# A change to a kernel

A Trainium2 kernel in Tile. Each change is traced through the code before it is run; then its result is given, and at the end why.

## The inputs

From the reference program:

~~~python
D_MODEL = 1024
BATCH = 1
SEQ = 512
DEPTH = 1
EPS = 1e-6
GLA_HEADS = 4
GLA_HDK = 48
GLA_HDV = 96
GLA_DK = GLA_HEADS * GLA_HDK
GLA_DV = GLA_HEADS * GLA_HDV
GLA_LR = 16
GLA_TAU = 16.0
GLA_CHUNK = 64
SB_HEADS = 6
SB_HD = 64
SB_W = SB_HEADS * SB_HD
SB_BLOCK = 128
POOL_WINDOWS = (2, 4, 8, 16)
POOL_GROUPS = 4
POOL_GC = 64
POOL_W = POOL_GROUPS * POOL_GC
POOL_MAX = 16
D_MIX = GLA_DV + SB_W + POOL_W
PROJ_SIZES = (GLA_DK, GLA_DK, GLA_DV, GLA_DV, GLA_LR, SB_W, SB_W, SB_W, POOL_W)
D_PROJ = GLA_DK * 2 + GLA_DV * 2 + GLA_LR + SB_W * 3 + POOL_W
MOE_GROUPS = 4
MOE_EPG = 8
N_EXPERTS = MOE_GROUPS * MOE_EPG
MOE_TOPK = 2
D_EXPERT = 256
PLE_DIM = 256
kernel_name = "hybrid_gla_stickbreak_pool_hmoe"
_drawn_inputs = setup_inputs
def setup_inputs(seed: int = 0) -> dict:
    key = jax.random.key(seed)
    ks = jax.random.split(key, 24)
    L, D = DEPTH, D_MODEL
    nrm = lambda k, shape, s: jax.random.normal(k, shape, jnp.float32) * s
    gain = lambda k, shape: 1.0 + 0.02 * jax.random.normal(k, shape, jnp.float32)
    return {
        "x": nrm(ks[0], (BATCH, SEQ, D), 1.0),
        "p": nrm(ks[1], (DEPTH, BATCH, SEQ, PLE_DIM), 1.0),
        "norm1_g": gain(ks[2], (L, D)),
        "w_in": nrm(ks[3], (L, D, D_PROJ), D ** -0.5),
        "gla_w_lr2": nrm(ks[4], (L, GLA_LR, GLA_DK), GLA_LR ** -0.5),
        "gla_b_lr": nrm(ks[5], (L, GLA_DK), 0.1),
        "gla_norm_g": gain(ks[6], (L, GLA_HDV)),
        "pool_w": nrm(ks[7], (L, POOL_GROUPS, POOL_GC, POOL_GC), POOL_GC ** -0.5),
        "pool_scale": gain(ks[8], (L, POOL_W)),
        "w_out": nrm(ks[9], (L, D_MIX, D), D_MIX ** -0.5),
        "norm2_g": gain(ks[10], (L, D)),
        "router_group_w": nrm(ks[11], (L, D, MOE_GROUPS), D ** -0.5),
        "router_group_b": nrm(ks[12], (L, MOE_GROUPS), 0.01),
        "router_exp_w": nrm(ks[13], (L, D, N_EXPERTS), D ** -0.5),
        "router_exp_b": nrm(ks[14], (L, N_EXPERTS), 0.01),
        "exp_w_gate": nrm(ks[15], (L, N_EXPERTS, D, D_EXPERT), D ** -0.5),
        "exp_w_up": nrm(ks[16], (L, N_EXPERTS, D, D_EXPERT), D ** -0.5),
        "exp_w_down": nrm(ks[17], (L, N_EXPERTS, D_EXPERT, D), D_EXPERT ** -0.5),
        "ple_norm_g": gain(ks[18], (L, D)),
        "ple_gate_w": nrm(ks[19], (L, D, D), D ** -0.5),
        "ple_gate_b": nrm(ks[20], (L, D), 0.01),
        "ple_proj_w": nrm(ks[21], (L, PLE_DIM, D), PLE_DIM ** -0.5),
        "final_norm_g": gain(ks[22], (D,)),
    }
def setup_inputs(seed=0):
    import zlib
    import numpy as np
    out = dict(_drawn_inputs(seed))
    spreads = {}
    factors = {'gla_norm_g': 14.157,
     'pool_scale': 11.63,
     'router_group_b': 8.0,
     'router_exp_b': 18.707,
     'ple_norm_g': 64.0,
     'ple_gate_b': 64.0,
     'final_norm_g': 8.01,
     'norm2_g': 4.388}
    for name, (base, spread) in spreads.items():
        noise = np.random.default_rng([zlib.crc32(name.encode()), seed]).standard_normal(out[name].shape)
        drawn = base * np.exp(spread * noise) if base else spread * noise
        out[name] = __import__('jax').numpy.asarray(drawn.astype(out[name].dtype))
    for name, factor in factors.items():
        out[name] = (out[name] * factor).astype(out[name].dtype)
    return out
~~~

## The kernel

This version passes the check below. Parts that the changes do not touch are left out, as marked.

~~~python
from contextlib import ExitStack, nullcontext
import concourse.bass as bass
import concourse.tile as tile
from concourse import mybir
from concourse._compat import with_exitstack
F32 = mybir.dt.float32
F32R = mybir.dt.float32r
BF = mybir.dt.bfloat16
I32 = mybir.dt.int32
U32 = mybir.dt.uint32
U8 = mybir.dt.uint8
AF = mybir.ActivationFunctionType
ALU = mybir.AluOpType
PSUM = bass.MemoryType.PSUM
P = 128
S = 512
D = 1024
NT = S // P
KC = D // P
EPS = 1e-6
NWP = 5
WO_EARLY = (4, 5, 6, 7)
WO_LATE = (3, 0, 1, 2)
ON_POOL = (0, 3, 7)
W_IN = (384, 400, 384, 384, 256, 384, 384)
FILL = (8, 3, 0, 1, 0, 1, 0, 1, 0, 1, 1, 1, 4, 2, 2, 2, 9)
PLE = (2, 1, 2, 2, 1, 2)
AHEAD = 3
NR, NL = 4, 9
CAP = 64
def bcast(ap, parts=P):
    return bass.AP(tensor=ap.tensor, offset=ap.offset, ap=[[0, parts]] + [list(a) for a in ap.ap])
class Banks:
    USES = {"pj": (0, 1, 2), "z": (3, 4, 5, 6), "po": (7,),
            "pe": (0, 1, 2), "gu": (0, 1), "dn": (2, 3), "sc": (4, 5), "s4": (4, 5, 2, 3), "pg": (0, 1, 2, 3),
            "xt": (6,), "ht": (7,)}
    def __init__(self, pool):
        self.pool, self.n = pool, {}
    def __call__(self, name, use):
        i = self.n[use] = self.n.get(use, -1) + 1
        banks = self.USES[use]
        return self.pool.tile([P, 512], F32, name=name, tag=f"b{banks[i % len(banks)]}")
def rsqrt_cols(nc, pool, ms, n, tag, K):
    r = pool.tile([P, n], F32, name=tag, tag=tag, bufs=2)
    nc.gpsimd.tensor_tensor(r, ms, K["mhalf"][:, :n], ALU.pow)
    return r
def split(nc, h, l, src):
    nc.scalar.activation(h, src, AF.Copy)
    nc.vector.tensor_tensor(l, src, h.bitcast(F32), ALU.subtract)
def out_proj(nc, K, mixh, mixl, hf, t, ks):
    p = K["ps"]("po", "pj")
    n = 0
    ts_, hs = slice(t * P, (t + 1) * P), slice(hf * 512, hf * 512 + 512)
    for i, k in enumerate(ks):
        for a, b in ((mixh, 0), (mixh, 1), (mixl, 0)):
            nc.tensor.matmul(p, a[k][:, ts_], K["wo"][k][:, b, hs], start=(n == 0), stop=(n == 3 * len(ks) - 1))
            n += 1
        if i < len(ks) - 1:
            yield
    y = K["h1"][t][:, hs]
    nc.vector.tensor_tensor(y, y, p, ALU.add)
    yield
def mixers(ctx, tc, A, K, dbg):
    nc = tc.nc
    V, SC, PE, G = nc.vector, nc.scalar, nc.tensor, nc.gpsimd
    ident, mix, ps = K["ident"], K["mix"], K["ps"]
    sv = mix.tile([P, NT, 512], F32, name="sv", tag="m0")[:, :, :384]
    chunk = {}
    for i, js in ((3, (2, 3)), (1, (4, 5)), (2, (6, 7))):
        m = mix.tile([P, len(js), 2, S], F32R, name="mx", tag=f"m{i}")
# ... lines 71 to 75 left out
    pp = pctx.enter_context(tc.tile_pool(name="proj", bufs=1, side="left"))
    gectx = ExitStack()
    ge = gectx.enter_context(tc.tile_pool(name="ge", bufs=1, side="right"))
    gqT = ge.tile([P, 2, S], F32, name="gqT")
    gkT = ge.tile([P, 2, S], F32, name="gkT")
    gv = ge.tile([P, NT, 384], F32, name="gv")
    gs = ge.tile([P, NT, 384], F32, name="gs")
    sp = ge.tile([P, NT, 256], F32, name="sp")
    ntri = ge.tile([P, P], F32R, name="ntri")
    nones = ge.tile([P, P], F32R, name="nones")
    cum = ge.tile([P, P], F32R, name="cum")
    mask = ge.tile([P, 64], F32, name="mask")
    wlr2 = ge.tile([P, 256], F32, name="wlr2")
    wpool = ge.tile([P, 2, P], F32, name="wpool")
    pcol = ge.tile([P, 5], F32, name="pcol")
    pcorr = ge.tile([P, 2, 16], F32, name="pcorr")
    gng = ge.tile([P, 384], F32, name="gng")
    sbctx = ExitStack()
    sb = sbctx.enter_context(tc.tile_pool(name="sb", bufs=1, side="right"))
    half = lambda name: sb.tile([P, 16 + S], F32, name=name, tag="half", bufs=4)
    sqk = {}
    skl = K["eu"].tile([P, 3, S], F32R, name="skl", tag="u7")
    en = [0]
    def e_tile():
        n, en[0] = en[0] % 6, en[0] + 1
        return (gs, gv)[n // 3].rearrange("p t n -> p (t n)")[:, 512 * (n % 3):512 * (n % 3) + 512]
    def pj():
        return ps("pj", "pj")
    def pz():
        return ps("z", "z")
    xh = [pp.tile([P, S], F32R, name=f"xh{i}") for i in range(KC)]
    xl = [pp.tile([P, S], F32R, name=f"xl{i}") for i in range(KC)]
    g1 = pp.tile([P, KC], F32, name="g1")
    nc.scalar.dma_start(g1, A["norm1_g"])
    wp = []
    def load_w(upto):
        with tc.high_priority() if len(wp) > 3 else nullcontext():
            while len(wp) < min(upto, 28):
                j, k0 = len(wp) // 4, 2 * (len(wp) % 4)
                raw = pp.tile([P, 2, 400], F32, name="wraw", tag="wraw", bufs=3)[:, :, :W_IN[j]]
                nc.sync.dma_start(raw, A["w_in"][j][:, k0:k0 + 2, :W_IN[j]])
                w = pp.tile([P, 2, 2, 400], F32R, name="wp", tag="wp", bufs=NWP)[:, :, :, :W_IN[j]]
                split(nc, w[:, 0], w[:, 1], raw)
                wp.append(w)
    def piece(j, k):
        load_w(4 * j + k // 2 + NWP)
        w = wp[4 * j + k // 2]
        return w[:, 0, k % 2], w[:, 1, k % 2]
    xr = []
    for k in range(KC):
        tag, n = ("half", 4) if k < 7 else ("a", 2)
        xr.append(e_tile() if k < 3 else sb.tile([P, S], F32, name="xr", tag=tag, bufs=n))
        ld = nc.sync.dma_start(xr[k], A["xT"][k])
        if k % 2 == 0:
            load_w(k // 2 + 1)
        SC.activation(xh[k], xr[k], AF.Copy, scale=g1[:, k:k + 1])
        V.scalar_tensor_tensor(xl[k], xr[k], g1[:, k:k + 1], xh[k].bitcast(F32), ALU.mult, ALU.subtract)
    for k in range(KC):
        SC.activation(xr[k], xr[k], AF.Square)
        if k > 1:
            (G if k % 2 else V).tensor_tensor(xr[k % 2], xr[k % 2], xr[k], ALU.add)
    V.tensor_tensor(xr[0], xr[0], xr[1], ALU.add)
    with tc.issue_after(ld.ins):
        nc.sync.dma_start(ident, A["ident"])
        tri = sb.tile([P, 1280], F32, name="tri", tag="tl", bufs=2)[:, :256]
# ... lines 141 to 147 left out
    onec = pp.tile([P, 1], F32, name="onec")
    V.memset(onec, 1.0)
    ms = pp.tile([P, NT], F32, name="ms")
    rs = pp.tile([P, NT], F32, name="rs")
    R = pp.tile([P, S], F32, name="R")
    def warm(n):
        z = K["eu"].tile([P, 512], BF, name="zero", tag="u6")
        V.memset(z, 0.0)
        p = pj()
        for _ in range(n):
            PE.matmul(p, z[:, :P], z, start=True, stop=True)
    def rms_cols():
        pm = ps("pm", "po")
        for t in range(NT):
            PE.matmul(pm[:, t:t + 1], xr[0][:, t * P:(t + 1) * P], onec, start=True, stop=True)
        V.tensor_scalar(ms, pm[:, :NT], 1.0 / D, EPS, ALU.mult, ALU.add)
        G.tensor_tensor(rs, ms, K["mhalf"][:, :NT], ALU.pow)
    def rms_row():
        pr = ps("pr", "po")
        for t in range(NT):
            PE.transpose(pr[:, t * P:(t + 1) * P], rs[:, t:t + 1].to_broadcast([P, P]), ident)
        SC.activation(R, pr, AF.Copy)
    def proj_T(j, blocks, at={}):
        p = [pj() for _ in blocks]
# ... lines 172 to 179 left out
        def rest():
            for (_, out, scale), q in zip(blocks, p):
                if isinstance(out, list):
                    for i, o in enumerate(out):
                        V.tensor_tensor(o, q[64 * i:64 * i + 64], R[64 * i:64 * i + 64], ALU.mult)
                elif scale is None:
                    V.tensor_tensor(out, q, R, ALU.mult)
                else:
                    V.scalar_tensor_tensor(out, q, scale, R, ALU.mult, ALU.mult)
        return rest
    def proj_tok(j, out, at={}, lr=None):
        p = [pz() if j == 1 else pj() for _ in range(3)] + [ps("po", "po") if j == 6 else pz()]
        n = 0
        for k in range(KC):
# ... lines 194 to 199 left out
        for t in range(NT):
            SC.activation(out[:, t, :], p[t][:, :384], AF.Copy, scale=rs[:, t:t + 1])
            if lr is not None:
                SC.activation(lr[:, t, :16], p[t][:, 384:400], AF.Copy, scale=rs[:, t:t + 1])
    off = {2: 0, 3: 256, 1: 384, 0: 768}
    def sb_head(h, out):
        c, i0 = h // 2, h % 2
        own = slice(64 * i0, 64 * i0 + 64)
        q, kk, kl = sqk[c][:, i0], sqk[c][:, 2 + i0], skl[own, c]
        th = sb.tile([P, 1280], F32R, name="th", tag="th", bufs=2)
        tl = sb.tile([P, 1280], F32R, name="tl", tag="tl", bufs=2)
        a = out[i0] = sb.tile([P, 1280], F32, name="a", tag="a", bufs=2)
        below = None
        def parts(o, n, t):
            V.tensor_copy(th[:, o:o + n], t[:, :n])
            V.tensor_tensor(tl[:, o:o + n], t[:, :n], th[:, o:o + n].bitcast(F32), ALU.subtract)
        for blocks in ((2, 3), (1,), (0,)):
            z = ps("z", "z")
# ... lines 218 to 232 left out
            SC.activation(e[:, :n], e[:, :n], AF.Ln, bias=1.0)
            V.scalar_tensor_tensor(tt[:, :n], z[:, :n], 0.0, e[:, :n], ALU.max, ALU.add)
            for b in blocks:
                o = off[b] - base
# ... lines 237 to 246 left out
            if b > 0:
                t = tt[:, P:S - b * P]
                V.tensor_tensor(t, t, tt[:, 2 * P:3 * P] if below is None else below, ALU.add)
                parts(base + P, S - b * P - P, t)
                below = tt[:, :S - b * P]
# ... lines 252 to 256 left out
    def sb_pair(c):
# ... lines 258 to 262 left out
        for b in range(NT):
            for i in range(2):
                a, h = aa[i], 2 * c + i
                PE.matmul(po[64 * i:64 * i + 64, b * P:], sv[:, b, 64 * h:64 * h + 64],
                          a[:, off[b]:off[b] + S - b * P], start=(b == 0), stop=(b == NT - 1),
                          skip_group_check=True)
        SC.activation(mixh[3 + c], po, AF.Copy)
        V.tensor_tensor(mixl[3 + c], po, mixh[3 + c].bitcast(F32), ALU.subtract)
    def pool_mix(c, u):
        w = [sb.tile([P, 1280], F32, name="pw", tag=("a", "tl")[c], bufs=2)[:, :16 + S] for _ in range(2)]
        cur = u
        steps = (1, 2) if c == 0 else (1, 2, 4, 8)
        for i, d in enumerate(steps):
            nxt = w[i % 2]
            lo = 64 if i == len(steps) - 1 else 0
            if lo:
                V.tensor_copy(nxt[:64, :], cur[:64, :])
# ... lines 280 to 282 left out
        V.tensor_tensor(cur[:, 16:32], cur[:, 16:32], pcorr[:, c, :], ALU.mult)
        V.scalar_tensor_tensor(cur[:, 16:], cur[:, 16:], pcol[:, c:c + 1], u[:, 16:], ALU.mult, ALU.subtract)
        p = pz()
        PE.matmul(p, wpool[:, c, :], cur[:, 16:], start=True, stop=True)
        y = e_tile()
        SC.activation(y, p, AF.Copy, scale=pcol[:, 2 + c:3 + c])
        split(nc, mixh[6 + c], mixl[6 + c], y)
    def log_sigmoid(out, x, tmp):
        SC.activation(tmp, x, AF.Abs)
        SC.activation(tmp, tmp, AF.Exp, scale=-1.0)
        SC.activation(tmp, tmp, AF.Ln, bias=1.0)
        V.scalar_tensor_tensor(out, x, 0.0, tmp, ALU.min, ALU.subtract)
    def gate_decay():
        for t in range(NT):
            p = pz()[:, :256]
            r = slice(32 * t, 32 * t + 32)
            PE.matmul(p, lrT[r], wlr2[r], start=True, stop=True)
            log_sigmoid(sp[:, t], p, e_tile()[:, :256])
    def gate_silu(t):
        tmp, sig = (gl.tile([P, 384], F32, name=n, tag=n, bufs=2) for n in ("tmp", "sig"))
        log_sigmoid(sig, gs[:, t, :], tmp)
        SC.activation(sig, sig, AF.Exp)
        G.tensor_tensor(gs[:, t, :], gs[:, t, :], gng, ALU.mult)
        G.tensor_tensor(gs[:, t, :], gs[:, t, :], sig, ALU.mult)
    def qk(j, *which, at={}):
        src = [half("sq")[:, :S] for _ in which]
        out = proj_T(j, [(i, x, 0.125 if kind == "q" else None) for x, (i, kind, c) in zip(src, which)], at)
        def rest():
            out()
            for x, (i, kind, c) in zip(src, which):
                if c not in sqk:
                    sqk[c] = K["eu"].tile([P, 4, S], F32R, name="sqk", tag=f"u{4 + c}")
                for e in range(2):
                    own, other = slice(64 * e, 64 * e + 64), slice(64 - 64 * e, 128 - 64 * e)
                    if kind == "q":
                        q = sqk[c][:, e]
                        SC.activation(q[own], x[own], AF.Copy)
                        V.tensor_tensor(q[other], x[own], q[own].bitcast(F32), ALU.subtract)
                    else:
                        k = sqk[c][:, 2 + e]
                        SC.activation(k[own], x[own], AF.Copy)
                        SC.activation(k[other], x[own], AF.Copy)
                        V.tensor_tensor(skl[own, c], x[own], k[own].bitcast(F32), ALU.subtract)
        return rest
    with tc.manual_schedule(engines={mybir.EngineType.PE}):
        warm(9)
        rest = qk(0, (0, "q", 0), (1, "k", 0), (2, "q", 1), at={7: rms_cols})
        lr = e_tile()[:, :128].rearrange("p (t c) -> p t c", t=NT)
        V.memset(lr, 1.0)
        proj_tok(1, sv, {1: rms_row, 2: rest}, lr)
        p = pj()
        PE.transpose(p[:, :128], lr.rearrange("p t c -> p (t c)"), ident)
        lrT = sp[:, 3, 128:]
        SC.activation(lrT, p[:, :128], AF.Copy)
    V.tensor_copy(ntri, tri[:, :P])
    V.tensor_copy(cum, tri[:, P:])
    V.memset(nones.bitcast(F32), -1.0)
    sb_pair(0)
    qk(2, (0, "k", 1), (1, "q", 2), (2, "k", 2))()
    sb_pair(1)
    for x in (gqT, gkT):
        G.memset(x[64:, 1], 0.0)
    proj_T(3, [(0, gqT[:, 0], None), (1, gkT[:, 0], None), (2, [gqT[:64, 1], gkT[:64, 1]], None)])()
    for x in (gqT, gkT):
        for i, src in enumerate((x[48:64, 0], x[112:, 0], x[48:64, 1])):
            nc.sync.dma_start(x[64 + 16 * i:80 + 16 * i, 1], src)
    sb_pair(2)
    us = [half("u") for _ in range(2)]
    for u in us:
        V.memset(u[:, :16], 0.0)
    proj_T(4, [(0, us[0][:, 16:], None), (1, us[1][:, 16:], None)])()
    gate_decay()
    pool_mix(0, us[0])
    pool_mix(1, us[1])
    proj_tok(5, gv)
    proj_tok(6, gs)
    K["wo"] = {}
    for k in WO_EARLY:
        w = K["wo"][k] = K["eu"].tile([P, 2, D], F32R, name="wo", tag=f"u{k}")
        for hf in range(2):
            raw = pp.tile([P, 2, 400], F32, name="wraw", tag="wraw", bufs=3).rearrange("p k n -> p (k n)")[:, :512]
            hs = slice(hf * 512, hf * 512 + 512)
            nc.sync.dma_start(raw, A["w_out"][k][:, hs])
            split(nc, w[:, 0, hs], w[:, 1, hs], raw)
    sbctx.close()
    pctx.close()
    hp = ctx.enter_context(tc.tile_pool(name="hp", bufs=1, side="left"))
    h1 = K["h1"] = [hp.tile([P, D], F32, name=f"h1_{t}") for t in range(NT)]
    for t in range(NT):
        nc.sync.dma_start(h1[t], A["x"][t * P:(t + 1) * P, :])
    parts = (step for t in range(NT) for hf in range(2) for step in out_proj(nc, K, mixh, mixl, hf, t, WO_EARLY))
    def fill(n):
        for _ in range(n):
            next(parts, None)
    gctx = ExitStack()
    gl = gctx.enter_context(tc.tile_pool(name="gl", bufs=1, side="right"))
    E1 = gl.tile([P, 2, S], F32, name="E1")
    spl, sph = (gl.tile([P, NT, 256], F32R, name="sp2", tag=tag) for tag in ("E2", "E3"))
    kot = sp
    spf = sp.rearrange("p t n -> p (t n)")
    att = [gl.tile([P, NT, 64], F32, name=f"att{h}") for h in range(4)]
    ST = mix.tile([P, 2, 7, 96], F32, name="ST", tag="m0")
    o = gv
    oms = gl.tile([P, NT, 4], F32, name="oms")
    causal = mask[:, None, :].bitcast(U32).to_broadcast([P, NT, 64])
    for h in range(4):
        G.memset(att[h], 0.0)
    for t in range(NT):
        SC.activation(sph[:, t], sp[:, t], AF.Copy)
        V.tensor_tensor(spl[:, t], sp[:, t], sph[:, t].bitcast(F32), ALU.subtract)
    chunks = lambda a: a.rearrange("p (n s) -> p n s", s=64)
    hv = lambda a: a.rearrange("p (h v) -> p h v", h=4)
    pe = ExitStack()
    pe.enter_context(tc.manual_schedule(engines={mybir.EngineType.PE}))
    cums = []
    for c in range(2):
        p = pz()
        for t in range(NT):
            for x in (sph, spl):
                PE.matmul(p[:, t * P:(t + 1) * P], x[:, t, c * P:(c + 1) * P], cum, start=(x is sph), stop=(x is spl))
        cums.append(p)
    E2, E3 = (gl.tile([P, 2, S], F32, name=tag, tag=tag) for tag in ("E2", "E3"))
    for c, p in enumerate(cums):
        SC.activation(E2[:, c, :], p, AF.Exp, scale=-1.0)
        SC.activation(E1[:, c, :], p, AF.Exp)
    for c in range(2):
        V.tensor_tensor(E2[:, c, :], E2[:, c, :], gkT[:, c, :], ALU.mult)
        V.scalar_tensor_tensor(gqT[:, c, :], gqT[:, c, :], pcol[:, 4:5], E1[:, c, :], ALU.mult, ALU.mult)
        V.tensor_tensor(chunks(E3[:, c, :]), chunks(E2[:, c, :]), chunks(E1[:, c, :])[:, :, 63:].to_broadcast([P, 8, 64]), ALU.mult)
    fill(FILL[0])
    for c in range(2):
        for i in range(2):
            p = ps("pa", "z")
            r0 = 64 * i
            for t in range(NT):
                for par in range(2):
                    n = slice(t * P + 64 * par, t * P + 64 * par + 64)
                    PE.matmul(p[64 * par:64 * par + 64, t * 64:t * 64 + 64], E2[r0:r0 + 64, c, n], gqT[r0:r0 + 64, c, n],
                              start=True, stop=True)
            V.copy_predicated(att[2 * c + i], causal, p[:, :256].rearrange("p (t n) -> p t n", t=NT))
    for t in range(NT):
        p = pz()
        for c in range(2):
            PE.transpose(p[:, c * P:(c + 1) * P], E3[:, c, t * P:(t + 1) * P], ident)
        SC.activation(kot[:, t, :], p[:, :256], AF.Copy)
    fill(FILL[1])
    gq2 = [gqT, E3]
    G.memset(E3[:64], 0.0)
    SC.activation(E3[64:], gqT[64:], AF.Copy)
    G.memset(gqT[64:], 0.0)
    for t in range(NT):
        gate_silu(t)
    for n in range(7):
        t, r = n // 2, slice(64 * (n % 2), 64 * (n % 2) + 64)
        p = ps("pkv", "z").rearrange("p (c n) -> p c n", c=2)
        for c in range(2):
            for i in range(2):
                PE.matmul(p[64 * i:64 * i + 64, c, :96], kot[r, t, c * P + 64 * i:c * P + 64 * i + 64],
                          gv[r, t, 192 * c + 96 * i:192 * c + 96 * i + 96], start=True, stop=True)
        for c in range(2):
            if n == 0:
                V.tensor_copy(ST[:, c, 0], p[:, c, :96])
            else:
                V.scalar_tensor_tensor(ST[:, c, n], ST[:, c, n - 1], E1[:, c, n * 64 + 63:n * 64 + 64], p[:, c, :96],
                                       ALU.mult, ALU.add)
        fill(FILL[2 + n])
    def heads(t):
        p = pz()
        for h in range(4):
            for par in range(2):
                r = slice(64 * par, 64 * par + 64)
                PE.matmul(p[r, 96 * h:96 * h + 96], att[h][r, t], gv[r, t, 96 * h:96 * h + 96],
                          start=(h == 0), stop=False, skip_group_check=True)
        for h in range(4):
            for par in range(2):
                n, c, i = 2 * t + par, h // 2, h % 2
                if n == 0:
                    continue
                PE.matmul(p[64 * par:64 * par + 64, 96 * h:96 * h + 96], gq2[i][:, c, n * 64:n * 64 + 64], ST[:, c, n - 1],
                          start=False, stop=False, skip_group_check=True)
        SC.activation(o[:, t, :], p[:, :384], AF.Copy)
        for h in range(4):
            SC.activation(spf[:, (h % 2) * 96:(h % 2) * 96 + 96], p[:, 96 * h:96 * h + 96], AF.Square, accum_out=oms[:, t, h:h + 1])
        V.tensor_scalar(oms[:, t], oms[:, t], 1.0 / 96, EPS, ALU.mult, ALU.add)
        ors = rsqrt_cols(nc, gl, oms[:, t], 4, "ors", K)
        V.tensor_tensor(hv(o[:, t]), hv(o[:, t]), ors[:, :, None].to_broadcast([P, 4, 96]), ALU.mult)
        V.tensor_tensor(o[:, t], gs[:, t], o[:, t], ALU.mult)
    def finish(t):
        p = ps("pt", "z")
        for c in range(3):
            PE.transpose(p[:, c * P:(c + 1) * P], o[:, t, c * P:(c + 1) * P], ident)
        pv = p[:, :384].rearrange("p (c n) -> p c n", c=3)
        ts_ = slice(t * P, (t + 1) * P)
        SC.activation(m[:, :, 0, ts_], pv[:, :2], AF.Copy)
        SC.activation(mixh[2][:, ts_], pv[:, 2], AF.Copy)
        V.tensor_tensor(m[:, :, 1, ts_], pv[:, :2], m[:, :, 0, ts_].bitcast(F32), ALU.subtract)
        V.tensor_tensor(mixl[2][:, ts_], pv[:, 2], mixh[2][:, ts_].bitcast(F32), ALU.subtract)
    for t in range(NT):
        heads(t)
        fill(FILL[9 + t])
    m = mix.tile([P, 2, 2, S], F32R, name="mx", tag="m0")
    for j in range(2):
        mixh[j], mixl[j] = m[:, j, 0], m[:, j, 1]
    for t in range(NT):
        finish(t)
        fill(FILL[13 + t])
    pe.close()
    if dbg:
        for i in range(8):
            dbg(f"mixh{i}", mixh[i].bitcast(F32))
            dbg(f"mixl{i}", mixl[i].bitcast(F32))
    gctx.close()
    gectx.close()
    return mixh, mixl
def body(tc, A, out, dbg=None, stage=9):
    nc = tc.nc
    G = nc.gpsimd
    with ExitStack() as ctx:
        K = {}
        per = ctx.enter_context(tc.tile_pool(name="per", bufs=1, side="left"))
        K["mix"] = ctx.enter_context(tc.tile_pool(name="mix", bufs=1, side="right"))
        K["ident"] = per.tile([P, P], F32, name="ident")
        K["mhalf"] = per.tile([P, 16], F32, name="mhalf")
        G.memset(K["mhalf"], -0.5)
        K["eu"] = ctx.enter_context(tc.tile_pool(name="eu", bufs=1, side="left"))
        K["ps"] = Banks(ctx.enter_context(tc.tile_pool(name="ps", bufs=1, space=PSUM)))
        nc.scalar.preload_act_table_set("natural_log_exp_and_others")
        mixh, mixl = mixers(ctx, tc, A, K, dbg)
        if stage >= 1:
            ffn(ctx, tc, A, K, mixh, mixl, out, dbg, stage)
def ffn(ctx, tc, A, K, mixh, mixl, out, dbg, stage):
    nc = tc.nc
    V, SC, PE, G = nc.vector, nc.scalar, nc.tensor, nc.gpsimd
    AX = mybir.AxisListType.X
    ident, mix = K["ident"], K["mix"]
    dram = ctx.enter_context(tc.tile_pool(name="dram", bufs=1, space=bass.MemoryType.DRAM))
    ul = ctx.enter_context(tc.tile_pool(name="ul", bufs=1, side="left"))
    cw = ctx.enter_context(tc.tile_pool(name="cw", bufs=1, side="left"))
    mw = ctx.enter_context(tc.tile_pool(name="mw", bufs=1, side="left"))
    ur = ctx.enter_context(tc.tile_pool(name="ur", bufs=1, side="right"))
    h1 = K["h1"]
    ring = [(ul, f"u{i}") for i in range(3, NL)] + [(K["eu"], f"u{k}") for k in WO_EARLY]
    ring += [(ul, "u2")] + [(ur, f"u{i}") for i in range(NR)]
    raw_slots = ring[NL - 4], (ul, "u2")
    wo_slots = [(ul, "u0"), (ul, "u1"), (mix, "m1"), (mix, "m2")]
    ring += wo_slots[:2]
    slot_of = {}
    def unit(dt, shape, slot=None):
        slot = slot or ring.pop(0)
        u = slot[0].tile(shape, dt, name="unit", tag=slot[1])
        slot_of[id(u)] = slot, u
        return u
    def free(*us):
        ring.extend(slot_of[id(u)][0] for u in us)
    def big(n, dt=F32, shape=(P, D)):
        return mw.tile(list(shape), dt, name="big", tag=f"big{n}")
    def xt_half(hf, dt=F32):
        return mw.tile([P, 4, P], dt, name="xT", tag=f"xT{hf}")
    order = ExitStack()
    order.enter_context(tc.manual_schedule(engines={mybir.EngineType.SP}))
    g2c = cw.tile([P, KC], F32, name="g2c")
    rw = cw.tile([P, KC, 36], F32, name="rw", tag="rw")
    rb = mw.tile([P, 36], F32, name="rb")
    cm = cw.tile([P, 3, P], BF, name="cm")
    io = cw.tile([P, 104], F32, name="io")
    g3c = cw.tile([P, KC], F32, name="g3c")
    stri, ones, identb = cm[:, 0], cm[:, 1], cm[:, 2]
    iota32, iota64 = io[:, 0:32], io[:, 32:96]
    cmf = cw.tile([P, 384], F32, name="cmf", tag="cmf")
    ps = K["ps"]
    wo = K["wo"]
    def load_wo():
        raws = [unit(F32, [P, 2, D], slot) for slot in raw_slots]
        for i, k in enumerate(WO_LATE):
            raw = raws[i // 2][:, i % 2]
            nc.sync.dma_start(raw, A["w_out"][k])
            wo[k] = unit(F32R, [P, 2, D], wo_slots[i])
            SC.activation(wo[k][:, 0], raw, AF.Copy)
            (V if i == 2 else G).tensor_tensor(wo[k][:, 1], raw, wo[k][:, 0].bitcast(F32), ALU.subtract)
    def part(hf, t, ks):
        for _ in out_proj(nc, K, mixh, mixl, hf, t, ks):
            pass
    slab, loads = {}, []
    def load_units(m=96):
        while ring and m and len(slab) < 96:
            n, m = len(slab), m - 1
            n = n - n % 6 + (0, 3, 1, 4, 2, 5)[n % 6]
            slab[n] = unit(F32, [P, 2048])
            loads.append(nc.sync.dma_start(slab[n], A["w_exp"][n // 3, n % 3]).ins)
            if len(loads) > AHEAD:
                tc.add_manual_dep(loads[-1], loads[-1 - AHEAD].name,
                                  mybir.DependencyInfo(mybir.DependencyClass.Sync, mybir.DependencyReason.DATA))
    load_wo()
    load_units(6)
    nc.sync.dma_start(g2c, A["norm2_c"])
    nc.sync.dma_start(rw, A["router_w"])
    nc.sync.dma_start(cmf, A["count_m"])
    nc.sync.dma_start(io, A["iotas"])
    nc.sync.dma_start(g3c, A["ple_norm_c"])
    load_units(3)
    nc.sync.dma_start(rb, bcast(A["router_b"]))
    load_units(2)
    pT = big(0)
    nc.sync.dma_start(pT, A["pT"])
    pW = unit(F32, [P, 2, D])
    nc.sync.dma_start(pW, A["ple_proj_w"])
    eo = [mix.tile([P, 2, D], F32, name="eo", tag=m) for m in ("m2", "m1")]
    def ple_steps():
        for j in range(8):
            t, hf = j // 2, j % 2
            p = ps("pe", "pe")
            for k in range(2):
                PE.matmul(p, pT[:, k * S + t * P:k * S + (t + 1) * P], pW[:, k, hf * 512:hf * 512 + 512], start=(k == 0), stop=(k == 1))
                if k:
                    e = SC.activation(eo[t // 2][:, t % 2, hf * 512:hf * 512 + 512], p, AF.Copy)
                yield e if k else None
    ple_left = ple_steps()
    def ple(n):
        return [next(ple_left) for _ in range(n)][-1]
    V.tensor_copy(cm.rearrange("p a b -> p (a b)"), cmf)
    V.tensor_tensor(rw, rw, g2c[:, :, None].to_broadcast([P, KC, 36]), ALU.mult)
    tnd = dram.tile([S, D], F32, name="tnd")
    Ab = mw.tile([P, NT, 32], BF, name="Ab")
    pr_ = cw.tile([P, 384], F32, name="pr", tag="cmf")
    posA = pr_[:, :128].rearrange("p (t e) -> p t e", t=NT)
    Rt = pr_[:, 128:].bitcast(BF).rearrange("p (t i c) -> p t i c", t=NT, i=16)
    V.tensor_copy(Rt[:, :, :, 6:8], io[:, 96:104].rearrange("p (t o c) -> p t o c", t=NT, o=1).to_broadcast([P, NT, 16, 2]))
    gp = mw.tile([P, NT, 8], F32, name="gp")
    V.memset(gp, -3.0e38)
    def small(name, n, dt=F32, bufs=2):
        return mw.tile([P, n], dt, name=name, tag=name, bufs=bufs)
    def zt(name):
        return ps(name, "z")
    rt_in = {}
    xg = []
    def route_in(t, hf):
        if hf == 0:
            rt_in[t] = small("ms2", 2), {}, ps("pl", "po")
        ms2, hT, pl = rt_in[t]
        hs = slice(hf * 512, hf * 512 + 512)
        p = zt("xt")
        for k in range(4):
            PE.transpose(p[:, k * P:(k + 1) * P], h1[t][:, (4 * hf + k) * P:(4 * hf + k + 1) * P], ident)
        hT[hf] = xt_half(hf)
        SC.activation(hT[hf].rearrange("p k n -> p (k n)"), p, AF.Copy)
        junk = mw.tile([P, 512], BF, name="junk", tag="hidT")
        SC.activation(junk, h1[t][:, hs], AF.Square, accum_out=ms2[:, hf:hf + 1])
    def logits(t, hf):
        ms2, hT, pl = rt_in[t]
        for k in range(4 * hf, 4 * hf + 4):
            PE.matmul(pl[:, :36], hT[hf][:, k % 4], rw[:, k], start=(k == 0), stop=(k == KC - 1))
    def route(t):
        (ms2, hT, pl), ms = rt_in[t], small("ms", 1)
        V.tensor_tensor(ms, ms2[:, 0:1], ms2[:, 1:2], ALU.add)
        V.tensor_scalar(ms, ms, 1.0 / D, EPS, ALU.mult, ALU.add)
        r = rsqrt_cols(nc, mw, ms, 1, "rs2", K)
        tn = xg[1] if t == NT - 1 else big(1)
        SC.activation(tn, h1[t], AF.Copy, scale=r)
        nc.sync.dma_start(tnd[t * P:(t + 1) * P, :], tn)
        yield
        lg = small("lg", 32)
        V.scalar_tensor_tensor(gp[:, t, :4], pl[:, :4], r, rb[:, :4], ALU.mult, ALU.add)
        V.scalar_tensor_tensor(lg, pl[:, 4:36], r, rb[:, 4:], ALU.mult, ALU.add)
        yield
        g8, gi = small("g8", 8, bufs=3), small("gi", 8, U32)
        V.max(g8, gp[:, t])
        yield
        V.max_index(gi, g8, gp[:, t])
        yield
        gf, oh = small("gf", 1), small("oh4", 4)
        V.tensor_copy(gf, gi[:, 0:1])
        yield
        V.tensor_scalar(oh, iota32[:, :4], gf, None, ALU.is_equal)
        V.tensor_scalar(gf, gf, 8.0, None, ALU.mult)
        yield
        pr, ein = small("pr", 32), small("ein", 8)
        V.tensor_tensor(pr.rearrange("p (g e) -> p g e", g=4), lg.rearrange("p (g e) -> p g e", g=4),
                        oh[:, :, None].to_broadcast([P, 4, 8]), ALU.mult)
        yield
        V.tensor_reduce(ein, pr.rearrange("p (g e) -> p e g", g=4), AX, ALU.add)
        yield
        e8, ei = small("e8", 8, bufs=3), small("ei", 8, U32)
        V.max(e8, ein)
        yield
        V.max_index(ei, e8, ein)
        yield
        id2 = small("id2", 2, bufs=3)
        V.tensor_scalar(id2, ei[:, 0:2], gf, None, ALU.add)
        yield
        c0 = small("c0", 32, bufs=3)
        V.tensor_scalar(c0, iota32, id2[:, 0:1], None, ALU.is_equal)
        yield
        V.scalar_tensor_tensor(Ab[:, t], iota32, id2[:, 1:2], c0, ALU.is_equal, ALU.add)
        chosen[t] = g8, e8, id2, c0
    def position(t):
        pp = zt("pp")
        for j in range(t):
            PE.matmul(pp[:, :32], ones, Ab[:, j], start=(j == 0), stop=False)
        PE.matmul(pp[:, :32], stri, Ab[:, t], start=(t == 0), stop=True)
        V.scalar_tensor_tensor(posA[:, t], Ab[:, t], -1024.0, pp[:, :32], ALU.mult, ALU.add)
    def weights(t, g8, e8, id2, c0):
        few = small("few", 8, bufs=3)
        ngm, d, ed, gsum = (few[:, i:i + 1] for i in range(4))
        ge = few[:, 4:]
        V.tensor_scalar(ngm, g8[:, 0:1], -1.0, None, ALU.mult)
        V.tensor_tensor(d, e8[:, 1:2], e8[:, 0:1], ALU.subtract)
        SC.activation(ge, gp[:, t, :4], AF.Exp, bias=ngm, accum_out=gsum)
        SC.activation(ed, d, AF.Exp)
# ... lines 691 to 700 left out
        V.tensor_copy(rt(0), pe(cw))
        V.tensor_tensor(pe(c0), pe(cw), rt(0), ALU.subtract)
        V.tensor_copy(rt(1), pe(c0))
        V.tensor_tensor(rt(2), pe(c0), rt(1), ALU.subtract)
    chosen = {}
    halves = [(t, hf) for t in range(NT) for hf in range(2)]
    def run(steps, n=99):
        for _ in range(n):
            if next(steps, 0) == 0:
                return False
        return True
    with tc.manual_schedule(engines={mybir.EngineType.PE}):
        for hf in range(2):
            part(hf, 0, WO_LATE[:2])
        for n in range(len(halves)):
            part(halves[n][1], halves[n][0], WO_LATE[2:] if n < 2 else WO_LATE)
            if n >= 3:
                logits(*halves[n - 3])
# ... lines 719 to 738 left out
    SL = mw.tile([P, 4, 8], F32, name="SL")
    wsl = mw.tile([P, 16], F32, name="wsl")
    idx = mw.tile([P, 16], I32, name="idx")
    xg2 = mix.tile([P, 2, D], F32, name="xg", tag="m0")
# ... lines 743 to 745 left out
    def slot_sums(i, c0, c1):
        p = ps("sl", "ht")
        for t in range(NT):
            PE.matmul(p[:, c0:c1], Dm[i][:, t].rearrange("p e s -> p (e s)"), Rt[:, t, i, c0:c1], start=(t == 0), stop=(t == NT - 1))
        V.tensor_copy(SL[:, i % 4, c0:c1], p[:, c0:c1])
    def one_hot(i, t):
        if t == 0:
            Dm[i] = mw.tile([P, NT, 2, 64], BF, name="Dm", tag="Dm")
        V.tensor_tensor(Dm[i][:, t], iota64[:, None, :].to_broadcast([P, 2, 64]),
                        posA[:, t, 2 * i:2 * i + 2, None].to_broadcast([P, 2, 64]), ALU.is_equal)
    def fetch(i):
        slot_sums(i, 6 if i < 2 else 0, 8)
        V.scalar_tensor_tensor(idx[:, i:i + 1], SL[:, i % 4, 6:7], 1024.0, SL[:, i % 4, 7:8], ALU.add, ALU.add)
        G.indirect_dma_start(out=xg[i % 2], out_offset=None, in_=tnd,
                             in_offset=bass.IndirectOffsetOnAxis(ap=idx[:, i:i + 1], axis=0),
                             bounds_check=S - 1, oob_is_err=False)
    def slots_of(i):
        for t in range(NT):
            one_hot(i, t)
        fetch(i)
    def slot_weights(i):
        if i < 2:
            slot_sums(i, 0, 6)
        for e in range(2):
            r = slice(64 * e, 64 * e + 64)
            V.tensor_reduce(wsl[r, i:i + 1], SL[r, i % 4, :6].rearrange("p (c e) -> p e c", e=2)[:, e], AX, ALU.add)
    def gather_T(i, hf):
        xTs[i, hf] = xt_half(hf)
        p = ps("xt", "dn" if hf else "xt")
        for k in range(4):
            PE.transpose(p[:, k * P:(k + 1) * P], xg[i % 2][:, (4 * hf + k) * P:(4 * hf + k + 1) * P], ident)
        V.tensor_tensor(xTs[i, hf], p.rearrange("p (a b) -> p a b", a=4),
                        g2c[:, 4 * hf:4 * hf + 4, None].to_broadcast([P, 4, P]), ALU.mult)
    hid_, out_, DTs = {}, {}, {}
    def gate_up(i, between):
# ... lines 781 to 788 left out
        sg, hid = mw.tile([P, 256], F32, name="sg", tag="hidT"), cw.tile([P, 256], F32, name="hid", tag="rw")
# ... lines 790 to 793 left out
    def onehot_T(i):
        pD = ps("pD", "xt").bitcast(BF)[:, :512].rearrange("p (t n) -> p t n", t=NT)
        for t in range(NT):
            PE.transpose(pD[:, t], Dm[i][:, t].rearrange("p e s -> p (e s)"), identb)
        def rest():
            DTs[i] = mw.tile([P, NT, P], F32R, name="DT", tag="DT") if i < 15 else xt_half(0, F32R)
            SC.activation(DTs[i], pD, AF.Copy)
        return rest
    def down(i, between=lambda n: None):
        w, hid = hid_[i]
        pT = ps("ht", "ht")[:, :256].rearrange("p (f n) -> p f n", f=2)
        hT = mw.tile([P, 2, P], F32, name="hidT", tag="hidT")
        for f in range(2):
            PE.transpose(pT[:, f], hid[:, f * P:(f + 1) * P], ident)
        SC.activation(hT, pT, AF.Copy)
        between(0)
        o = out_[i] = []
        for hf in range(2):
# ... lines 812 to 818 left out
            oh, ol = o2[:, 0], o2[:, 1]
            SC.activation(oh, dn, AF.Copy)
            if hf:
                between(2)
            V.tensor_tensor(ol, dn, oh.bitcast(F32), ALU.subtract)
            o.append((oh, ol))
            if not hf:
                between(1)
    def scatter(i, j, use="sc"):
        DT, o, t, hf = DTs[i], out_[i], j // 2, j % 2
        sc = ps("sc", use)
        for q in range(2):
            PE.matmul(sc, DT[:, t], o[hf][q], start=(q == 0), stop=(q == 1))
        y = h1[t][:, 512 * hf:512 * hf + 512]
        return lambda: V.tensor_tensor(y, y, sc, ALU.add)
    gr, gw = [], {}
    def gate_load():
        for j in range(4):
            gr.append(unit(F32, [P, 2, D]))
            nc.sync.dma_start(gr[j], A["ple_gate_w"][:, 2 * j:2 * j + 2])
    def gate_hi(k):
        w = gw[k] = unit(F32R, [P, 2, D], gw_slots[k])
        SC.activation(w[:, 0], gr[k // 2][:, k % 2], AF.Copy, scale=g3c[:, k:k + 1])
    def gate_lo(k):
        w, raw, g = gw[k], gr[k // 2][:, k % 2], g3c[:, k:k + 1]
        if k in ON_POOL:
            G.tensor_tensor(raw, raw, g.to_broadcast([P, D]), ALU.mult)
            G.tensor_tensor(w[:, 1], raw, w[:, 0].bitcast(F32), ALU.subtract)
        else:
            V.scalar_tensor_tensor(w[:, 1], raw, g, w[:, 0].bitcast(F32), ALU.mult, ALU.subtract)
    order.enter_context(tc.manual_schedule(engines={mybir.EngineType.PE}))
    with tc.manual_schedule(engines={mybir.EngineType.DVE}):
# ... lines 851 to 889 left out
    hold = dram.tile([1, 1], I32, name="hold")
    nc.sync.dma_start(hold, idx[:1, 1:2])
    load_units()
    def between(i):
        def go(k):
            if i > 0 and k in (3, 5, 7):
                scatter(i - 1, k - 3)()
                scatter(i - 1, k - 2)()
            if k == (0 if i else 3) and i + 2 < 16:
                slots_of(i + 2)
            if k == 4:
                for t in range(NT):
                    one_hot(i, t)
            if k == (2 if i > 1 else 6):
                slot_weights(i)
            if k == 5 and i + 1 < 16:
                gather_T(i + 1, 0)
        return go
    def behind(i):
        rest = []
        def go(n):
            if n == 0:
                rest.append(onehot_T(i))
            if n < 2 and i > 0:
                scatter(i - 1, 6 + n)()
            if n == (0 if i == 15 else 1):
                rest[0]()
        return go
    ends = ExitStack()
    for i in range(16):
# ... lines 920 to 929 left out
        if i == 14:
            gate_load()
            rows = mix.tile([P, 2, D], F32, name="rows", tag="m0")
# ... lines 933 to 938 left out
    def mean_sq(ms, m):
        if ms is None:
            ms = small("ms", 1)
            V.tensor_scalar(ms, m, 1.0 / D, EPS, ALU.mult, ALU.add)
        else:
            V.scalar_tensor_tensor(ms, m, 1.0 / D, ms, ALU.mult, ALU.add)
        return ms
    hT, rh = {}, {}
    def turn(t, hf):
        if hf == 0:
            hT[t] = unit(F32R, [P, 2, D], tT_slots[t])
        p = ps("xt", "xt" if hf else "ht")
        for k in range(4):
            PE.transpose(p[:, k * P:(k + 1) * P], h1[t][:, (4 * hf + k) * P:(4 * hf + k + 1) * P], ident)
        hs = slice(hf * 512, hf * 512 + 512)
        SC.activation(hT[t][:, 0, hs], p, AF.Copy)
        return lambda: V.tensor_tensor(hT[t][:, 1, hs], p, hT[t][:, 0, hs].bitcast(F32), ALU.subtract)
    def rms(t):
        m2 = small("pm", 2)
        for hf in range(2):
            SC.activation(junk[:, hf], h1[t][:, hf * 512:hf * 512 + 512], AF.Square, accum_out=m2[:, hf:hf + 1])
        ms = mean_sq(mean_sq(None, m2[:, 0:1]), m2[:, 1:2])
        rh[t] = rsqrt_cols(nc, mw, ms, 1, "rsp", K)
    def prep(t):
        for hf in range(2):
            turn(t, hf)()
        rms(t)
    def gate(t, p, k, hs, ab, start, stop):
        ks = slice(k * P, k * P + P)
        for n, (a, b) in enumerate(ab):
            PE.matmul(p, hT[t][:, a, ks], gw[k][:, b, hs], start=start and n == 0, stop=stop and n == len(ab) - 1)
    def finish(t, pieces, first=lambda j, p, hs: None):
        m, ms, ot = small("lm", 4), None, big(t % 2)
        h3 = [h3s[:, 2 * (t % 2) + hf] for hf in range(2)]
        for j, (hf, c, n, p) in enumerate(pieces):
            hs = slice(hf * 512 + c, hf * 512 + c + n)
            first(j, p, hs)
            g = h3[hf][:, c:c + n]
# ... lines 977 to 983 left out
        r = rsqrt_cols(nc, mw, ms, 1, "rsl", K)
        SC.activation(ot[:, :512], ot[:, :512], AF.Copy, scale=r)
        nc.scalar.dma_start(out[t * P:(t + 1) * P, :512], ot[:, :512])
        V.tensor_scalar(ot[:, 512:], ot[:, 512:], r, None, ALU.mult)
        nc.sync.dma_start(out[t * P:(t + 1) * P, 512:], ot[:, 512:])
    def last(t, at={}):
        def products(j, p, hs):
            for k in range(KC):
                at.get((j, k), int)()
                gate(t, p, k, hs, ((0, 0), (0, 1), (1, 0)), k == 0, k == KC - 1)
        pieces = [(0, 0, 512), (1, 0, 512)] if t < NT - 1 else [(0, 0, 512), (1, 0, 256), (1, 256, 256)]
        finish(t, [(hf, c, n, ps("pg", "pg")[:, :n]) for hf, c, n in pieces], products)
    def tail(t0):
        for t in range(t0, NT):
            last(t, {(0, 4): lambda: prep(t + 1)} if t + 1 < NT else {})
    def sums(*js):
        for j in js:
            scatter(15, j, "s4")()
    def behind_hid(n):
        behind(15)(n)
        if n == 1:
            gate_hi(0)
            gate_lo(0)
        if n == 2:
            sums(0)
    pg = [ps("pg", "pg") for _ in range(2)]
    def gate_0(k, ab):
        for hf in range(2):
            gate(0, pg[hf], k, slice(hf * 512, hf * 512 + 512), ab, k == 0 and ab[0] == (0, 0), k == KC - 1 and ab[0] == (0, 1))
    def early(*ks):
        for k in ks:
            gate_0(k, ((0, 0), (1, 0)))
# ... lines 1016 to 1063 left out
    cws = mw.tile([P, NT, 32], F32, name="cws", tag="DT")
# ... lines 1065 to 1068 left out
    om, on = mw.tile([P, 1], BF, name="om"), mw.tile([1, 1], I32, name="on")
    omx = small("omx", 1)
    V.tensor_reduce(omx, cws, mybir.AxisListType.XY, ALU.max)
    V.tensor_scalar(om, omx, 0.0, None, ALU.is_gt)
    po = ps("pov", "xt")
# ... lines 1074 to 1076 left out
    def overflow():
        ocd = dram.tile([32, P, NT], F32, name="ocd")
        for t in range(NT):
            nc.sync.dma_start(ocd.rearrange("e p t -> p e t")[:, :, t], cws[:, t])
        with tc.For_i(0, 32, 1) as e:
# ... lines 1082 to 1084 left out
            oc = mw.tile([P, NT], F32, name="oc")
            nc.sync.dma_start(oc, ocd[bass.ds(e, 1)].rearrange("o p n -> (o p) n"))
            for t in range(NT):
# ... lines 1088 to 1099 left out
                sg, hid = mw.tile([P, 256], F32, name="sg", tag="hidT"), cw.tile([P, 256], F32, name="hid", tag="rw")
# ... lines 1101 to 1103 left out
                hT = mw.tile([P, 2, P], F32, name="hidT", tag="hidT")
                for f in range(2):
                    PE.transpose(pT[:, f], hid[:, f * P:(f + 1) * P], ident)
                SC.activation(hT, pT, AF.Copy)
                for hf in range(2):
                    dn = ps("dn", "dn")
# ... lines 1110 to 1118 left out
def pack(inp):
# ... lines 1120 to 1135 left out
    def pad48(a):
        return np.pad(a.reshape(-1, 4, 48), ((0, 0), (0, 0), (0, 16))).reshape(-1, 256)
# ... lines 1138 to 1151 left out
    for i in range(4):
        r = slice(64 * (i % 2), 64 * (i % 2) + 64)
        wp[r, i // 2, r] = g["pool_w"][0, i]
    d["pool_w"] = wp
# ... lines 1156 to 1161 left out
    d["gla_g"] = np.tile(g["gla_norm_g"].reshape(-1), 4)
    i = np.arange(P)
    same = (i[:, None] // 64) == (i[None, :] // 64)
# ... lines 1165 to 1196 left out
_NAMES = ("x", "p", "norm1_g", "w_in", "gla_w_lr2", "gla_b_lr", "gla_norm_g", "pool_w", "pool_scale", "w_out",
          "norm2_g", "router_group_w", "router_group_b", "router_exp_w", "router_exp_b", "exp_w_gate", "exp_w_up",
          "exp_w_down", "ple_norm_g", "ple_gate_w", "ple_gate_b", "ple_proj_w", "final_norm_g")
def kernel(**inputs):
# ... lines 1201 to 1206 left out
    for n, a in packed.items():
        a = np.ascontiguousarray(a)
        arrays[f"in_{n}_dram"] = a
        A[n] = nc.dram_tensor(f"in_{n}_dram", a.shape, mybir.dt.from_np(a.dtype), kind="ExternalInput").ap()
    out = nc.dram_tensor("out_0_dram", (S, D), F32, kind="ExternalOutput").ap()
# ... lines 1212 to 1216 left out
~~~

## The check

Each version is built for the chip and then run in the instruction-level simulator with its race detector on. The run must end, and the outputs must be finite and agree with the reference within bounds. A version can fail by a data race, a semaphore race, a deadlock, NaN or inf, wrong values, a read of memory that it has not written, or a refusal by the build. The simulator fills memory that was never written with NaN and refuses most reads of bytes that still belong to an earlier tile. Tile gives a tile its slot at its first write; tiles of one tag take their slots in the order in which the code first writes them, while other ready work may be reordered; a deadlock over slots is found when the kernel is built.

## Change 1, to the kernel above

~~~diff
--- before.py
+++ after.py
@@ -426,10 +426,6 @@
             PE.transpose(p[:, c * P:(c + 1) * P], E3[:, c, t * P:(t + 1) * P], ident)
         SC.activation(kot[:, t, :], p[:, :256], AF.Copy)
     fill(FILL[1])
-    gq2 = [gqT, E3]
-    G.memset(E3[:64], 0.0)
-    SC.activation(E3[64:], gqT[64:], AF.Copy)
-    G.memset(gqT[64:], 0.0)
     for t in range(NT):
         gate_silu(t)
     for n in range(7):
@@ -453,12 +449,11 @@
                 r = slice(64 * par, 64 * par + 64)
                 PE.matmul(p[r, 96 * h:96 * h + 96], att[h][r, t], gv[r, t, 96 * h:96 * h + 96],
                           start=(h == 0), stop=False, skip_group_check=True)
-        for h in range(4):
-            for par in range(2):
-                n, c, i = 2 * t + par, h // 2, h % 2
-                if n == 0:
-                    continue
-                PE.matmul(p[64 * par:64 * par + 64, 96 * h:96 * h + 96], gq2[i][:, c, n * 64:n * 64 + 64], ST[:, c, n - 1],
+        for n in range(max(2 * t, 1), 2 * t + 2):
+            par = n % 2
+            for h in range(4):
+                c, r = h // 2, slice(64 * (h % 2), 64 * (h % 2) + 64)
+                PE.matmul(p[64 * par:64 * par + 64, 96 * h:96 * h + 96], gqT[r, c, n * 64:n * 64 + 64], ST[r, c, n - 1],
                           start=False, stop=False, skip_group_check=True)
         SC.activation(o[:, t, :], p[:, :384], AF.Copy)
         for h in range(4):
~~~

### Trace

1. The diff, hunk by hunk.
- Hunk 1 removes `gq2 = [gqT, E3]` and three writes: `G.memset(E3[:64], 0.0)`, `SC.activation(E3[64:], gqT[64:], AF.Copy)`, `G.memset(gqT[64:], 0.0)`. It touches `E3` (pool `gl`, tag "E3", [128, 2, 512]) and `gqT` (pool `ge`, [128, 2, 512]).
- Hunk 2 rewrites the second matmul loop of `heads`. The loop order becomes n, then h. The operands change from 128 partitions (`gq2[i][:, c, ...]`, `ST[:, c, n - 1]`) to 64 partitions (`gqT[r, c, ...]`, `ST[r, c, n - 1]`) with `r` starting at 64·(h % 2). The output slice of `p = pz()` (one bank of tags b3 to b6) and the flags `start=False, stop=False` are unchanged.

2. Does the new loop cover the same (n, h) pairs? For t=0, `range(max(0, 1), 2)` gives n=1. For t=1 it gives n=2, 3, for t=2 n=4, 5, and for t=3 n=6, 7. The old loop had `n = 2 * t + par` and skipped n == 0, which is the same set. `par = n % 2` equals the old `par`. The largest indices are `ST[r, c, 6]` (dimension 7) and `gqT` columns 448:512, both in bounds.

3. Is the arithmetic the same? In the old code, i=0 used `gqT` with partitions 64 to 127 zeroed, so the sum over 128 partitions reduced to `gqT[:64]` against `ST[:64]`. For i=1 it used `E3`, zero in 0 to 63 and a copy of `gqT[64:]` above, so the sum reduced to the original `gqT[64:]` against `ST[64:]`. The new code reads exactly those halves: h=0 takes r=0:64, c=0; h=1 takes r=64:128, c=0; h=2 takes r=0:64, c=1; h=3 takes r=64:128, c=1. With `G.memset(gqT[64:], 0.0)` gone, `gqT[64:]` keeps the scaled values. The products agree up to the dropped zero terms.

4. Who writes the bytes now read? `gqT` is written on all 128 partitions by `V.scalar_tensor_tensor(gqT[:, c, :], gqT[:, c, :], pcol[:, 4:5], E1[:, c, :], ALU.mult, ALU.mult)` for c=0, 1. `ST[:, c, 0]` is written by `V.tensor_copy(ST[:, c, 0], p[:, c, :96])` and `ST[:, c, n]` for n=1 to 6 by the `scalar_tensor_tensor` that follows. Both are Vector writes ahead of TensorE reads on tracked tiles, so Tile places the waits. No unwritten byte is read.

5. What goes with the removed block? The waits removed are: the `E3` memset and copy waiting for the transposes `PE.transpose(..., E3[:, c, t * P:(t + 1) * P], ident)`; the `gqT[64:]` memset waiting for the ScalarE copy and the "pa" matmuls; the `heads` matmuls waiting for all three writes. After the change `E3` has no access beyond the transposes, and `gqT` has no write after step 4's line. The name `gq2` has no other printed use. The removed waits guarded only the removed writes, and none of them separated two matmuls of the second loop.

6. Are the operands legal? Both `gqT[r, ...]` and `ST[r, ...]` start at the same partition, 0 or 64, and the output starts at partition 64·par. The Trainium skill, TensorE: Matmul & The Clock Gate, states that the tile position takes its row from the start partition of the two SBUF operands and its column from the start partition of the PSUM output, at 0, 32, 64 or 96. The positions (0,0), (64,0), (0,64), (64,64) satisfy that. The shape is K=64, M=64, N=96 in fp32, and columns 96h:96h+96 end at 384, inside the bank of 512.

7. Do the written-bits still give accumulation? The first loop has `start=(h == 0)` for par=0 (partitions 0 to 63) and par=1 (partitions 64 to 127), which clears the bank's bits on each pair of quadrants once. Heads 1 to 3 then overwrite their own columns and set their bits. The second loop has `start=False` throughout and lands on columns 0:384 whose bits are set, so it adds. MATMULs start and complete in program order, as the page cited in step 6 states, so within one row tile the adds follow the first writes. The new loop order does not disturb this.

8. Do two row tiles now write the same bank and quadrant? The writes for t=1 are listed in issue order, as (row tile, output partitions, columns).
- First loop, h=0 to 3: (0, 0:64, 96h), then (64, 64:128, 96h). Row tile and output quadrants move together, so different row tiles write different quadrants.
- Second loop, n=2, par=0: h=0 (0, 0:64, 0:96), h=1 (64, 0:64, 96:192), h=2 (0, 0:64, 192:288), h=3 (64, 0:64, 288:384).
- Second loop, n=3, par=1: h=0 (0, 64:128, 0:96), h=1 (64, 64:128, 96:192), h=2 (0, 64:128, 192:288), h=3 (64, 64:128, 288:384).
Consecutive matmuls alternate between row tile 0 and row tile 64 while the bank and the two quadrants stay the same. In the old code these matmuls spanned all 128 rows, which the zero padding existed to permit.

9. The first trip, t=0, has only n=1, par=1. The last matmul of the first loop is (64, 64:128, 288:384). The next is h=0 at (0, 64:128, 0:96), then h=1 at (64, 64:128, 96:192). The first pair of different row tiles in one bank and quadrant therefore appears at the very first new matmul. The last trip, t=3, repeats the pattern of t=1 with n=6, 7.

10. Is anything between them? The Trainium skill, PSUM — Partial Sum Buffer, states that different row tiles must not access one bank at the same time, that software has to synchronise them, and that two such writes into one bank and quadrant raise the collision error at four or more fp32 columns per matmul. Here each has 96 columns. Program order does not separate them, because matmuls on distinct row tiles run concurrently, starting a few nanoseconds apart. Tile gives two TensorE instructions queue order only; all these writes go to the single `p = pz()`. For t=0, h=0 and h=1 read the same tiles `gqT` and `ST[.., 0, 0]`, written by the same instructions, so no wait for data falls between them. No `fill` call lies inside `heads`. The pair is unordered on every trip.

11. The neighbouring loops show the constraint respected: "pa" takes a new `ps("pa", "z")` per `i`, and "pkv" uses one row slice `r` per bank. The new loop is the only printed place that alternates row tiles within one bank and quadrant.

12. Remaining places. No tile is added or removed, so space is unchanged. The sequence of `pz()` calls and tags is unchanged, so no new slot cycle arises. The left-out lines of `proj_T` that fill the PSUM for `gqT` are not touched by the diff.

13. Weighing. Values, indices, first writes and operand legality all close (steps 2 to 7). One fault remains, present on every schedule: back-to-back TensorE writes from row tiles 0 and 64 into one PSUM bank and quadrant, first met in `heads(0)` at n=1. The forecast is a failure by PSUM bank conflict; a refusal at build or a pass are the less likely alternatives.

Verdict before the run: it fails with a data race (chance of passing: 17 in 100).

### Result

The version failed with a data race.

~~~text
PsumBankConflict: PSUM bank conflict (core 0): PE WRITE(z_1754) and the earlier PE WRITE(z_1754) both use PSUM bank 6, partitions 64-95, and nothing orders them: the earlier instruction is PE instruction #863 and engine PE is only synchronized with PE instructions through #837. PSUM collision: two Tensor Engine matmuls from different row tiles (stationary operands at SBUF partitions 64 and 0, tiling mode 64x64) write the same PSUM bank quadrant (partitions 64-127 and 64-127) without ordering. The PE array runs different row tiles of one tiling mode concurrently; on trn2 this is NRT error 1004 (PSUM_COLLISION) at 4 or more fp32 columns per matmul and silently wrong sums at 1-2 columns.
Prior Instruction I-1762 :  PE Matmult out=[dt.float32@z_1754_set+33056:[[512, 64], [1, 96]]] in=[dt.float32@gv_83_set+98592:[[1536, 64], [1, 96]], dt.float32@att3_1517_set+16384:[[256, 64], [1, 64]]] start_tensor_calc=False stop_tensor_calc=False tile_size=(64, 64) tile_position=(64, 64) 
Current Instruction I-1763 :  PE Matmult out=[dt.float32@z_1754_set+32768:[[512, 64], [1, 96]]] in=[dt.float32@ST_1518_set:[[1344, 64], [1, 96]], dt.float32@gqT_81_set+64:[[1024, 64], [1, 64]]] start_tensor_calc=False stop_tensor_calc=False tile_size=(64, 64) tile_position=(0, 64) 
~~~

## Trying a fix

Steps 9 and 10 found this fault: I-1762 is the first loop's last write at tile (64, 64), from `att3`, and I-1763 the second loop's `h=0` write at (0, 64), from `gqT` and `ST`. Both reach bank 6 of `p`; each row tile needs its own bank.

~~~diff
--- before.py
+++ after.py
@@ -444,5 +444,5 @@
         fill(FILL[2 + n])
     def heads(t):
-        p = pz()
+        p, q = pz(), pz()
         for h in range(4):
             for par in range(2):
@@ -454,9 +454,17 @@
             for h in range(4):
                 c, r = h // 2, slice(64 * (h % 2), 64 * (h % 2) + 64)
-                PE.matmul(p[64 * par:64 * par + 64, 96 * h:96 * h + 96], gqT[r, c, n * 64:n * 64 + 64], ST[r, c, n - 1],
-                          start=False, stop=False, skip_group_check=True)
+                cross = h % 2 != par
+                dst = q if cross else p
+                PE.matmul(dst[64 * par:64 * par + 64, 96 * h:96 * h + 96], gqT[r, c, n * 64:n * 64 + 64], ST[r, c, n - 1],
+                          start=cross, stop=cross, skip_group_check=True)
         SC.activation(o[:, t, :], p[:, :384], AF.Copy)
+        for n in range(max(2 * t, 1), 2 * t + 2):
+            par = n % 2
+            r = slice(64 * par, 64 * par + 64)
+            y = o[r, t].rearrange("p (c i v) -> p c i v", c=2, i=2)[:, :, 1 - par]
+            z = q[r, :384].rearrange("p (c i v) -> p c i v", c=2, i=2)[:, :, 1 - par]
+            V.tensor_tensor(y, y, z, ALU.add)
         for h in range(4):
-            SC.activation(spf[:, (h % 2) * 96:(h % 2) * 96 + 96], p[:, 96 * h:96 * h + 96], AF.Square, accum_out=oms[:, t, h:h + 1])
+            SC.activation(spf[:, (h % 2) * 96:(h % 2) * 96 + 96], o[:, t, 96 * h:96 * h + 96], AF.Square, accum_out=oms[:, t, h:h + 1])
         V.tensor_scalar(oms[:, t], oms[:, t], 1.0 / 96, EPS, ALU.mult, ALU.add)
         ors = rsqrt_cols(nc, gl, oms[:, t], 4, "ors", K)
~~~

In `p`, each output half now receives only row tile 64·par; in `q`, only the other one. Vector adds the written columns of `q` to `o`, with one PSUM input, before the squares read `o`. At t=0 the unwritten half of `q` is never read. Two of the four "z" banks serve each trip. The new risks are the strided head views and bank rotation; both resemble forms already used, so a pass is likely. Chance of passing: 88 in 100.

The patched version passed the check.

The pass confirms the separation by row tile in each quadrant and the sums in `o`; the patched version was not run on a chip. It cures the fault and keeps the 64-partition operands without `gq2`. It gives up full accumulation in PSUM: a second "z" bank and Vector adds precede the squares. "each row tile needs its own bank" is too strong: `p` still takes both row tiles, in different quadrants.

## Why change 1 failed

The rule is that of the Trainium skill, PSUM — Partial Sum Buffer: two matmuls from different row tiles may not write one bank and quadrant at once, and software must keep them apart. Before the change the second loop's operands spanned all 128 partitions, with zeros in the unused half, so its matmuls were not a second row tile of the first loop's mode. A chip would raise error 1004 here (not run).

The trace in hindsight. Steps 8 to 10 decided it, and step 9 named the very pair that the message reports. Step 10 argued the missing wait on the later pair h=0, h=1, which the run did not reach; for the reported pair the message states that nothing orders it. The first result settles both doubts of step 13: the build accepted the operands, and nothing ordered the pair. The failing run compared no values. The patched version, which reads the same halves of `gqT` and `ST` as step 3 traced, did agree with the reference; it tests step 7 only for the heads that still accumulate in `p`. Step 12 mentioned the left-out lines of `proj_T` without resting on them.

To carry over. When a change cuts matmul operands to slices of fewer than 128 partitions, list row tile, bank and output quadrants for consecutive matmuls, including the last matmul of the loop before. Two row tiles of one tiling mode may not write one bank and quadrant at once: give them different banks or quadrants, or let the second wait for the first to complete.
